# Two-layer attention, convolution and product-key expert retrieval over 512 tokens

A Trainium2 kernel in raw Bass, and a series of changes to it. Each change is traced through the code, then its result is given.

The kernel processes four blocks (two layers, two 256-token halves); each has a mixer (attention, pooling, convolution, projections) and a peer phase that retrieves 16 experts per head for 8 heads. On the tensor, scalar and vector engines `interleave` alternates the peer chunks of block `m` with slices of the mixer of block `m + 1`, weighted by `work`. Vector code routes heads and forms dot products of `gather` rows with `xc` in `hdot`, scalar code turns them into scaled diagonals, and tensor code accumulates expert rows in `ysum`, which `add_tile` adds to `x`. Pool issues the indirect gathers into a ring of `SLOTS` slots, freed by `s_yc`. Mixer matmuls rotate through `BANKS` PSUM banks: `s_ready` marks a job as produced and `s_done` as consumed.

## The inputs

The reference program's inputs, by name, type and shape:

~~~text
x: float32 [1, 512, 1024]
norm1_g: float32 [2, 1024]
w_in: float32 [2, 1024, 2304]
w_pool: float32 [2, 4, 64, 64]
swa_q_norm: float32 [2, 64]
swa_k_norm: float32 [2, 64]
swa_sinks: float32 [2, 4]
conv_w: float32 [2, 3, 256]
diff_q_norm: float32 [2, 32]
diff_k_norm: float32 [2, 32]
lam_q1: float32 [2, 32]
lam_k1: float32 [2, 32]
lam_q2: float32 [2, 32]
lam_k2: float32 [2, 32]
out_norm_g: float32 [2, 1024]
w_out: float32 [2, 1024, 1024]
norm2_g: float32 [2, 1024]
w_query: float32 [2, 1024, 2048]
sub_keys: float32 [2, 2, 128, 128]
peer_u: float32 [2, 16384, 1024]
peer_v: float32 [2, 16384, 1024]
~~~

## The kernel

This version passes the check below. Parts that the changes do not touch are left out, as marked.

~~~python
import math
from contextlib import ExitStack
from itertools import chain as chain_of
import numpy as np
import concourse.bass as bass
from concourse import mybir
DEPTH, SEQ, DM = 2, 512, 1024
P = 128
HALF = 256
TT = HALF // P
NBLK = 2 * DEPTH
KD = DM // P
EPS = 1e-6
PAD = 16
HEADS, TOPK, NKEYS = 8, 16, 128
CH = 4
CHUNKS = HEADS * TT * TOPK // CH
SLOTS = 9
NDIAG = 4
WS = 4
BIG = 3.0e38
MASK = -1.0e30
ZQB, ZKB, ZQD, ZKD = (0, 1), 2, (3, 4), (5, 6)
NORMED = 7
ZP, ZH, ZG, ZC = (7, 8), (9, 12), (10, 13), (11, 14)
NZ = 15
NV = 3
AHEAD = (4, 2)
MEANS_AT, CONV_AT = (2, 4), (6, 8)
POOL_AT = 9
WBLOCKS = NZ + NV + 8 + 16
ITEMS = 16
YORDER = (4, 5, 0, 1, 2, 3, 6, 7)
SP_G1, SP_G2, SP_OG, SP_QKG, SP_CONV, SP_SINK, SP_LAM = 0, 8, 16, 24, 31, 37, 41
SP_N = SP_LAM + 128
CC_ID, CC_O64, CC_O32, CC_DB, CC_DD, CC_IOTA, CC_INVW, CC_CORR, CC_SLI, CC_EPS, CC_ID64 = (
    0, 128, 256, 384, 640, 1152, 1168, 1170, 1202, 1206, 1207)
QUAD = 64
CC_N = CC_ID64 + QUAD
def slope(h):
    return 2.0 ** -(h + 1)
def lam_init(layer):
    return 0.8 - 0.6 * float(np.exp(-0.3 * layer))
def layout_jobs(half):
# ... lines 45 to 69 left out
    for i in range(16):
        jobs.append((("q", i), "act", NZ + NV + 8 + i))
        if i % 2:
            jobs.append((("sk", 0, i // 2), "act", None))
    jobs += [(("sk", 1, h), "act", None) for h in range(HEADS)]
    return jobs
JOBS = [layout_jobs(half) for half in range(2)]
NJOBS = len(JOBS[0])
JOB_AT = [{name: n for n, (name, _, _) in enumerate(jobs)} for jobs in JOBS]
JOB_BY = {name: by for name, by, _ in JOBS[0]}
JOBS_OF = {by: sum(b == by for _, b, _ in JOBS[0]) for by in ("act", "dve")}
JOB_NTH = [{name: sum(b == by for _, b, _ in jobs[:n + 1]) for n, (name, by, _) in enumerate(jobs)} for jobs in JOBS]
W_JOB = {w: name for name, _, w in JOBS[0] if w is not None}
BANKS = 6
def work(half):
    return ([9, 6, 6] + [8] * (NORMED + NV) + [6] + [11] * 8 + [12 if half else 10] * (ITEMS - 7)
            + [10] * (8 - ITEMS + POOL_AT) + [8] * 8 + [9, 6, 6] + [8, 8, 2] * HEADS + [3] * 4)
SLICES = len(work(0))
TAIL = 3 * (HEADS - 1) + 4
def item(a, t0):
    swa = a < 8
    t, h = t0 + a % 8 // 4, a % 4
    return swa, t, h, (max(t - 1, 0) if swa else 0)
def build(nc, x_d, wall_d, small_d, consts_d, g2b_d, late_d, uv_d, out_d):
    f32, u32 = mybir.dt.float32, mybir.dt.uint32
    ALU, ACT, AX = mybir.AluOpType, mybir.ActivationFunctionType, mybir.AxisListType.X
    ctx = ExitStack()
    with ctx:
        def sb(name, *shape, dt=f32):
            return ctx.enter_context(nc.sbuf_tensor(name, [P, *shape], dt))
        def sem(name):
            return ctx.enter_context(nc.semaphore(name))
        x = sb("x", SEQ // P, DM)
        gather = sb("gather", SLOTS, 2 * DM)
        xnT = sb("xnT", KD, HALF)
        shared = sb("shared", 16 * HALF + 512)
# ... lines 106 to 140 left out
        scratch = sb("scratch", 768)
        hot = scratch[:, 0:512].rearrange("p (k a) -> p k a", a=TOPK)
        sc2 = scratch[:, 512:768].rearrange("p (c k) -> p c k", c=2)
        pool_sum = scratch[:, 0:2 * (PAD + HALF)].rearrange("p (i t) -> p i t", i=2)
        cand = sb("cand", TOPK, TOPK)
        cand2 = sb("cand2", TOPK, TOPK)
        best_v = sb("best_v", TOPK)
        best_p = sb("best_p", TOPK, dt=u32)
        pos_u = sb("pos_u", 2, TOPK, dt=u32)
        pos_f = sb("pos_f", 2, TOPK)
        ij = sb("ij", 2, TOPK)
        idx = sb("idx", 2, TOPK, dt=u32)
        neg_best = sb("neg_best", 1)
        gate_e = sb("gate_e", TOPK)
        gate_s = sb("gate_s", 2)
        gate = sb("gate", 2, TOPK)
        hdot = sb("hdot", 2, CH)
        gel = sb("gel", 2, CH)
        amp = sb("amp", 2, CH)
        diag = sb("diag", NDIAG, QUAD)
        bank = [ctx.enter_context(nc.psum_tensor(f"bank{i}", [P, 512], f32)) for i in range(BANKS)]
        ysum = ctx.enter_context(nc.psum_tensor("ysum", [P, DM], f32))
        s_const = sem("s_const")
        s_late = sem("s_late")
        s_g2b = sem("s_g2b")
        s_xin = [sem(f"s_xin{t}") for t in range(TT)]
        s_xrest = sem("s_xrest")
        s_w = [sem(f"s_w{i}") for i in range(WS)]
        s_ready = sem("s_ready")
        s_done = {"act": sem("s_done_act"), "dve": sem("s_done_dve")}
        s_prep = sem("s_prep")
# ... lines 172 to 196 left out
        def ready(eng, m, name):
            eng.wait_ge(s_ready, m * NJOBS + JOB_AT[m % 2][name] + 1)
        def done(eng, m, name):
            by = JOB_BY[name]
            eng.wait_ge(s_done[by], m * JOBS_OF[by] + JOB_NTH[m % 2][name])
        def bank_of(m, name):
            return bank[(m * NJOBS + JOB_AT[m % 2][name]) % BANKS]
# ... lines 204 to 208 left out
        CONSTS = 16 * 2
        def zcol(layer, first):
            return small[:, layer, first:first + 1]
        def z_home(i, half):
            c = half * HALF
            if i == ZKB:
                return kB[:, c:c + HALF]
            if i in ZKD:
                return kD[:, i - ZKD[0], c:c + HALF]
            if i in ZP:
                return pT[:, i - ZP[0], PAD + c:PAD + c + HALF]
            order = ZQB + ZQD + ZH + ZG + ZC
            return zt[:, order.index(i), :]
        def head_start(mixer, ran=0):
            for _ in range(SLICES - TAIL - ran):
                next(mixer)
            return mixer
        def interleave(m, mixer, peer, first, slices_first=False):
            slices = work((m + 1) % 2) if m + 1 < NBLK else []
            rest = mixer(m + 1) if m + 1 < NBLK else iter(())
            if m == 0:
                slices = [3] * 3 + work(0)[SLICES - TAIL + 3:] + slices
                rest = chain_of(first, rest)
            ran, spent, total = 0, 0, sum(slices)
            for c in range(CHUNKS):
                if not slices_first:
                    next(peer)
                while ran < len(slices) and spent * (CHUNKS - 2) < (c + 1) * total:
                    next(rest)
                    spent += slices[ran]
                    ran += 1
                if slices_first:
                    next(peer)
            for _ in peer:
                pass
            for _ in rest:
                pass
        block = ctx.enter_context(nc.Block())
        @block.sync
        def _(sp):
# ... lines 249 to 253 left out
            def load_w(n):
                m, b = divmod(n, WBLOCKS)
                if n >= WS:
                    pm, pb = divmod(n - WS, WBLOCKS)
                    ready(sp, pm, W_JOB[pb])
                sp.dma_start(w[:, n % WS, :, :], wall_d[m // 2, b]).then_inc(s_w[n % WS], 16)
# ... lines 260 to 264 left out
            for n in range(WS, NBLK * WBLOCKS):
# ... lines 266 to 270 left out
                if m and m % 2 == 0 and b == NZ + NV + 12:
                    sp.wait_ge(s_h, (m - 1) * CHUNKS + CHUNKS // 2 + 1)
                    sp.dma_start(g2b[:, :], g2b_d[m // 2]).then_inc(s_g2b, 16)
            first = SEQ // P * (DEPTH - 1)
            for t in range(SEQ // P):
                sp.wait_ge(s_x, first + t + 1)
                sp.dma_start(out_d[t * P:(t + 1) * P, :], x[:, t, :]).then_inc(s_out, 16)
            sp.wait_ge(s_out, 16 * (SEQ // P))
        @block.gpsimd
        def _(pool):
            for m in range(NBLK):
                for head in range(TT * HEADS):
                    g = m * TT * HEADS + head
                    pool.wait_ge(s_idx, g + 1)
                    for k in range(TOPK):
                        n = g * TOPK + k
                        if n >= SLOTS:
                            pool.wait_ge(s_yc, n - SLOTS + 1)
                        pool.indirect_dma_start(
                            gather[:, n % SLOTS, :], None, uv_d[m // 2],
                            bass.IndirectOffsetOnAxis(ap=idx[:, g % 2, k:k + 1], axis=0)
                        ).then_inc(s_g[n % SLOTS], 16)
        def mixer_pe(pe, m):
            layer, half = divmod(m, 2)
            t0 = half * TT
            def start(name):
                n = m * NJOBS + JOB_AT[half][name]
                if n >= BANKS:
                    pm, pj = divmod(n - BANKS, NJOBS)
                    done(pe, pm, JOBS[pm % 2][pj][0])
                return bank_of(m, name)
            def weights(b):
                n = m * WBLOCKS + b
                pe.wait_ge(s_w[n % WS], 16 * (n // WS + 1))
                return w[:, n % WS, :, :]
            def transposes(kind, which):
                yield
                for t in range(TT):
                    pe.wait_ge(s_xn, 4 * m + which + t + 1)
                    for h in range(2):
                        ps = start((kind, t, h))
                        for k in range(4):
                            d = 4 * h + k
                            mm = nc.tensor.transpose(ps[:, k * P:(k + 1) * P], xn[:, t, d * P:(d + 1) * P], ident)
                        mm.then_inc(s_ready, 1)
                    yield
            def project(name, b):
                wt = weights(b)
                ps = start(name)
                for d in range(KD):
                    mm = nc.tensor.matmul(ps[:, 0:HALF], wt[:, d, :], xnT[:, d, :], start=d == 0, stop=d == KD - 1)
                mm.then_inc(s_ready, 1)
            if m == 0:
                pe.wait_ge(s_const, CONSTS)
            yield from transposes("xT", 0)
            done(pe, m, ("xT", TT - 1, 1))
            for i in range(NORMED + NV):
                if i < NORMED:
                    project(("z", i), i)
                else:
                    wt = weights(i)
                    ps = start(("v", i - NORMED))
                    for t in range(TT):
                        for d in range(KD):
                            mm = nc.tensor.matmul(ps[:, t * P:(t + 1) * P], xnT[:, d, t * P:(t + 1) * P], wt[:, d, :],
                                                  start=d == 0, stop=d == KD - 1)
                    mm.then_inc(s_ready, 1)
                if 0 < i <= NORMED:
                    ps = start(("n", i - 1))
                    pe.wait_ge(s_sq, 15 * m + i)
                    nc.tensor.matmul(ps[:, 0:HALF], ones64 if i - 1 <= ZKB else ones32, sq[:, (15 * m + i - 1) % 2, :],
                                     start=True, stop=True).then_inc(s_ready, 1)
# ... lines 343 to 345 left out
            def sum_squares(n):
                ps = start(("y", n))
                pe.wait_ge(s_sq, 15 * m + NORMED + n + 1)
                nc.tensor.matmul(ps[:, 0:HALF], ones64, sq[:, (15 * m + NORMED + n) % 2, :], start=True, stop=True)\
                    .then_inc(s_ready, 1)
            def attn_scores(a):
                swa, t, h, k0 = item(a, t0)
                tq, keys = (t - t0) * P, slice(k0 * P, (t + 1) * P)
                for mp in range(1 if swa else 2):
# ... lines 355 to 358 left out
                    else:
                        row = 64 * (h % 2) + 32 * mp
                        rows = slice(row, row + 32)
                        q, k = zt[rows, 2 + h // 2, tq:tq + P], kD[rows, h // 2, keys]
                    nc.tensor.matmul(ps[:, 0:(t + 1 - k0) * P], q, k, start=True, stop=True).then_inc(s_ready, 1)
            pe.wait_ge(s_nrm, 15 * m + NORMED)
            for a in range(ahead):
                attn_scores(a)
            yield
            for a in range(ITEMS + 1):
                if a < ITEMS:
                    swa, t, h, k0 = item(a, t0)
                    ps = start(("t", a))
                    pe.wait_ge(s_pw, ITEMS * m + a + 1)
                    for b in range(t + 1 - k0):
                        mm = nc.tensor.transpose(ps[:, b * P:(b + 1) * P], at[:, a % ahead, 0, b * P:(b + 1) * P], ident)
                    mm.then_inc(s_ready, 1)
                    if a + ahead < ITEMS:
                        attn_scores(a + ahead)
                if a:
# ... lines 379 to 384 left out
                    for b in range(n):
                        mm = nc.tensor.matmul(ps[rows, 0:P], vAll[:, k0 + b, col:col + 64],
                                              ptb[:, (a - 1) % ahead, b * P:(b + 1) * P], start=b == 0, stop=b == n - 1)
                    mm.then_inc(s_ready, 1)
                if a < NZ - NORMED:
                    project(("z", NORMED + a), NV + NORMED + a)
                if a == POOL_AT:
                    pe.wait_ge(s_late, 16 * (layer + 1))
                    for j in range(2):
                        ps = start(("pool", j))
                        pe.wait_ge(s_pd, 2 * m + j + 1)
                        nc.tensor.matmul(ps[:, 0:HALF], wpool[:, j, :], pd[:, j, :], start=True, stop=True)\
                            .then_inc(s_ready, 1)
# ... lines 398 to 400 left out
            for n in range(ITEMS - POOL_AT, 8):
                sum_squares(n)
                yield
            pe.wait_ge(s_nrm, 15 * m + 13)
            for i in range(8):
                wt = weights(NZ + NV + i)
                ps = start(("out", i))
                for t in range(TT):
                    for n, c in enumerate(YORDER):
                        if i == t == 0 and n == 6:
                            pe.wait_ge(s_nrm, 15 * m + 15)
                        mm = nc.tensor.matmul(ps[:, t * P:(t + 1) * P], yT[:, c, t * P:(t + 1) * P], wt[:, c, :],
                                              start=n == 0, stop=n == 7)
                mm.then_inc(s_ready, 1)
                yield
            yield from transposes("x2T", 2)
            done(pe, m, ("x2T", TT - 1, 1))
            def key_scores(t, h):
                ps = start(("sk", t, h))
                done(pe, m, ("q", 2 * h + 1))
                for k in range(2):
                    hc = 2 * h + k
                    mm = nc.tensor.matmul(ps[:, k * P:(k + 1) * P], qT[:, hc, t * P:(t + 1) * P],
                                          skt[:, k, :], start=True, stop=True)
                mm.then_inc(s_ready, 1)
            for i in range(16):
                project(("q", i), NZ + NV + 8 + i)
                yield
                if i % 2:
                    key_scores(0, i // 2)
                    yield
            for h in range(HEADS):
                key_scores(1, h)
                if h % 2:
                    yield
        def chunk_pe(pe, c):
            for j in range(CH):
                n = c * CH + j
                k = n % (HEADS * TOPK)
                if k == 0 and n:
                    pe.wait_ge(s_x, n // (HEADS * TOPK))
                pe.wait_ge(s_dg, n + 1)
                for hf in range(2):
                    for q in range(2):
                        toks, outs = (slice(QUAD * i, QUAD * (i + 1)) for i in (q, hf))
                        mm = nc.tensor.matmul(ysum[outs, q * 512:(q + 1) * 512], diag[toks, n % NDIAG, :],
                                              gather[toks, n % SLOTS, DM + hf * 512:DM + (hf + 1) * 512],
                                              start=k == 0, stop=k == HEADS * TOPK - 1)
                mm.then_inc(s_yc, 1)
        def peer_pe(pe, m):
            for c in range(CHUNKS):
                chunk_pe(pe, m * CHUNKS + c)
                yield
        @block.tensor
        def _(pe):
            first = head_start(mixer_pe(pe, 0))
            for m in range(NBLK):
                interleave(m, lambda n: mixer_pe(pe, n), peer_pe(pe, m), first, slices_first=True)
        def mixer_act(act, m):
            layer, half = divmod(m, 2)
            t0 = half * TT
            mean = 1.0 / DM
            def x_rms(which):
                for t in range(TT):
                    if m == 0 and which == 0:
                        act.wait_ge(s_xin[t], 16)
                    nc.scalar.activation(xn[:, t, :], x[:, t0 + t, :], ACT.Square, accum_out=ss[:, which + t:which + t + 1])\
                        .then_inc(s_actc, 1)
                    actc[0] += 1
                    act.wait_ge(s_actc, actc[0])
                    nc.scalar.activation(sdv[:, which + t:which + t + 1], ss[:, which + t:which + t + 1], ACT.Sqrt,
                                         bias=eps, scale=mean).then_inc(s_sd, 1)
                for _ in range(TT + 1):
                    yield
            def square(n, src):
                nn = 15 * m + n
                if nn >= 2:
                    pm, pn = divmod(nn - 2, 15)
                    ready(act, pm, ("n", pn) if pn < NORMED else ("y", pn - NORMED))
                nc.scalar.activation(sq[:, nn % 2, :], src, ACT.Square).then_inc(s_sq, 1)
            def root(name, n, width):
                nn = 15 * m + n
                ready(act, m, name)
                if nn >= 2:
                    act.wait_ge(s_nrm, nn - 1)
                nc.scalar.activation(sd[:, nn % 2, :], bank_of(m, name)[:, 0:HALF], ACT.Sqrt, bias=eps,
                                     scale=1.0 / width).then_inc(s_done["act"], 1)
            def empty(name, out, in_):
                ready(act, m, name)
                nc.scalar.activation(out, in_, ACT.Copy).then_inc(s_done["act"], 1)
# ... lines 491 to 494 left out
            elif layer:
                act.wait_ge(s_x, 2 * m - 2)
            if m:
                ready(act, m - 1, ("x2T", TT - 1, 1))
# ... lines 499 to 515 left out
            def square_y(n):
                if n in complete:
                    complete[n]()
                square(NORMED + n, yT[:, YORDER[n], :])
# ... lines 520 to 573 left out
            def key_scores(t, h):
                if m:
                    act.wait_ge(s_idx, TT * HEADS * (m - 1) + HEADS * t + h + 1)
                empty(("sk", t, h), scores[:, t, 2 * h:2 * h + 2, :],
                      bank_of(m, ("sk", t, h))[:, 0:2 * NKEYS].rearrange("p (c k) -> p c k", c=2))
            for i in range(16):
                empty(("q", i), qT[:, i, :], bank_of(m, ("q", i))[:, 0:HALF])
                yield
                if i % 2:
                    key_scores(0, i // 2)
                    yield
            for h in range(HEADS):
                key_scores(1, h)
                if h % 2:
                    yield
        def gate_exp(act, g):
            act.wait_ge(s_gm, g + 1)
            nc.scalar.activation(gate_e[:, :], best_v[:, :], ACT.Exp, bias=neg_best[:, :],
                                 accum_out=gate_s[:, 0:1]).then_inc(s_ge, 1)
        def last_diagonals(act, c):
            for j in range(CH):
                n, k = c * CH + j, c % 4 * CH + j
                act.wait_ge(s_hlast, j + 1)
                nc.scalar.activation(gel[:, c % 2, j:j + 1], hdot[:, c % 2, j:j + 1], ACT.Gelu).then_inc(s_gl, 1)
                act.wait_ge(s_gl, c + j + 1)
                nc.scalar.activation(amp[:, c % 2, j:j + 1], gel[:, c % 2, j:j + 1], ACT.Copy,
                                     scale=gate[:, c // 4 % 2, k:k + 1]).then_inc(s_a, 1)
                act.wait_ge(s_a, n + 1)
                act.wait_ge(s_yc, n - NDIAG + 1)
                nc.scalar.activation(diag[:, n % NDIAG, :], ident64, ACT.Copy, scale=amp[:, c % 2, j:j + 1]).then_inc(s_dg, 1)
        def diagonals(act, c):
            act.wait_ge(s_h, c + 1)
            nc.scalar.activation(gel[:, c % 2, :], hdot[:, c % 2, :], ACT.Gelu).then_inc(s_gl, 1)
            act.wait_ge(s_gl, c + 1)
            if c % 4 == 0:
                act.wait_ge(s_gate, c // 4 + 1)
            for j in range(CH):
                k = c % 4 * CH + j
                nc.scalar.activation(amp[:, c % 2, j:j + 1], gel[:, c % 2, j:j + 1], ACT.Copy,
                                     scale=gate[:, c // 4 % 2, k:k + 1]).then_inc(s_a, 1)
            for j in range(CH):
                n = c * CH + j
                act.wait_ge(s_a, n + 1)
                if n >= NDIAG:
                    act.wait_ge(s_yc, n - NDIAG + 1)
                nc.scalar.activation(diag[:, n % NDIAG, :], ident64, ACT.Copy, scale=amp[:, c % 2, j:j + 1]).then_inc(s_dg, 1)
        def peer_act(act, m):
            for c in range(CHUNKS):
                if m * CHUNKS + c == NBLK * CHUNKS - 1:
                    last_diagonals(act, m * CHUNKS + c)
                else:
                    diagonals(act, m * CHUNKS + c)
                g = m * TT * HEADS + c // 4 + 1
                if c % 4 == 1 and g < NBLK * TT * HEADS:
                    gate_exp(act, g)
                yield
        actc = [0]
        s_actc = sem("s_actc")
        @block.scalar
        def _(act):
            mixer = mixer_act(act, 0)
            next(mixer)
            act.wait_ge(s_lsum, 1)
            nc.scalar.activation(lam_e[:, :, :], lam_s[:, :, :], ACT.Exp).then_inc(s_lexp, 1)
            first = head_start(mixer, 1)
            gate_exp(act, 0)
            for m in range(NBLK):
                interleave(m, lambda n: mixer_act(act, n), peer_act(act, m), first)
        V = nc.vector
        chained = [0]
        def chain(dve, ins):
            chained[0] += 1
            ins.then_inc(s_chain, 1)
            dve.wait_ge(s_chain, chained[0])
        def mixer_dve(dve, m):
# ... lines 649 to 665 left out
            def normalise(n, tile, gain):
                nn = 15 * m + n
                done(dve, m, ("n", n) if n < NORMED else ("y", n - NORMED))
                chain(dve, V.reciprocal(sd[:, nn % 2, :], sd[:, nn % 2, :]))
                V.scalar_tensor_tensor(tile, tile, gain, sd[:, nn % 2, :], ALU.mult, ALU.mult).then_inc(s_nrm, 1)
# ... lines 671 to 675 left out
            elif layer:
                dve.wait_ge(s_x, 2 * m - 2)
            yield from normalise_x(0, "xT", SP_G1, [r1[:, t:t + 1] for t in range(TT)])
            for i in range(NORMED + NV):
# ... lines 680 to 684 left out
            def attn_bias(a):
# ... lines 686 to 700 left out
                else:
                    V.tensor_scalar(st[:, s, 2:4], st[:, s, 0:2], -scale, None, ALU.mult).then_inc(s_nb, 1)
            def attn_weights(a):
                swa, t, h, k0 = item(a, t0)
# ... lines 705 to 711 left out
                else:
# ... lines 713 to 715 left out
                    V.scalar_tensor_tensor(at[:, s, 0, 0:cols], at[:, s, 1, 0:cols], st[:, s, 10:11],
                                           at[:, s, 0, 0:cols], ALU.mult, ALU.add).then_inc(s_pw, 1)
            c0 = half * HALF
            def pool_tile(j):
# ... lines 720 to 747 left out
            def conv_tile(j):
                done(dve, m, ("z", ZC[j]))
                hh, gg, cg = (z_home(z[j], half) for z in (ZH, ZG, ZC))
                yc = yT[:, 4 + j, :]
                chain(dve, V.tensor_tensor(cT[:, j, PAD + c0:PAD + c0 + HALF], cg, hh, ALU.mult))
                tap = [cT[:, j, PAD + c0 - 2 + k:PAD + c0 - 2 + k + HALF] for k in range(3)]
                wc = [zcol(layer, SP_CONV + 2 * k + j) for k in range(3)]
                chain(dve, V.tensor_scalar(yc, tap[0], wc[0], None, ALU.mult))
                chain(dve, V.scalar_tensor_tensor(yc, tap[1], wc[1], yc, ALU.mult, ALU.add))
                chain(dve, V.scalar_tensor_tensor(yc, tap[2], wc[2], yc, ALU.mult, ALU.add))
                V.tensor_tensor(yc, yc, gg, ALU.mult).then_inc(s_cv, 1)
            def normalise_y(n):
                normalise(NORMED + n, yT[:, YORDER[n], :], zcol(layer, SP_OG + YORDER[n]))
# ... lines 761 to 782 left out
            for i in range(8):
                ready(dve, m, ("out", i))
                V.tensor_tensor(x[:, t0:t0 + TT, i * P:(i + 1) * P],
                                bank_of(m, ("out", i))[:, 0:HALF].rearrange("p (t c) -> p t c", t=TT),
                                x[:, t0:t0 + TT, i * P:(i + 1) * P], ALU.add).then_inc(s_done["dve"], 1)
                yield
            done(dve, m, ("out", 7))
            yield from normalise_x(2, "x2T", SP_G2, [r2[:, t0 + t:t0 + t + 1] for t in range(TT)])
            for i in range(3 * HEADS + 4):
                yield
        def top16(dve, vals, spare, tv, ti):
            chain(dve, V.max(tv[:, 0:8], vals))
            V.max_index(ti[:, 0:8], tv[:, 0:8], vals)
            chain(dve, V.match_replace(spare, tv[:, 0:8], vals, -BIG))
            chain(dve, V.max(tv[:, 8:16], spare))
            chain(dve, V.max_index(ti[:, 8:16], tv[:, 8:16], spare))
        def route_keys(dve, m, head):
            t, h = divmod(head, HEADS)
            done(dve, m, ("sk", t, h))
            for c in range(2):
                top16(dve, scores[:, t, 2 * h + c, :], sc2[:, c, :], top_v[:, c, :], top_i[:, c, :])
            V.tensor_copy(top_f[:, :, :], top_i[:, :, :])
            chain(dve, V.tensor_tensor(cand[:, :, :], top_v[:, 0, :].unsqueeze(2).to_broadcast([P, TOPK, TOPK]),
                                       top_v[:, 1, :].unsqueeze(1).to_broadcast([P, TOPK, TOPK]), ALU.add))
        def route_experts(dve, m, head):
            g = m * TT * HEADS + head
            flat = lambda c: c[:, :, :].rearrange("p a b -> p (a b)")
            if g:
                dve.wait_ge(s_ge, g)
            top16(dve, flat(cand), flat(cand2), best_v, best_p)
            V.tensor_scalar(neg_best[:, :], best_v[:, 0:1], -1.0, None, ALU.mult).then_inc(s_gm, 1)
            V.tensor_scalar(pos_u[:, 0, :], best_p[:, :], 4, None, ALU.logical_shift_right)
            chain(dve, V.tensor_scalar(pos_u[:, 1, :], best_p[:, :], 15, None, ALU.bitwise_and))
            chain(dve, V.tensor_copy(pos_f[:, :, :], pos_u[:, :, :]))
            both = [P, 2 * TOPK, TOPK]
            chain(dve, V.tensor_tensor(
                hot[:, :, :], pos_f[:, :, :].rearrange("p c k -> p (c k)").unsqueeze(2).to_broadcast(both),
                cc[:, CC_IOTA:CC_IOTA + TOPK].unsqueeze(1).to_broadcast(both), ALU.is_equal))
            hot4 = hot[:, :, :].rearrange("p (c k) a -> p c k a", c=2)
            chain(dve, V.tensor_tensor(hot4, hot4, top_f[:, :, :].unsqueeze(2).to_broadcast([P, 2, TOPK, TOPK]), ALU.mult))
            chain(dve, V.tensor_reduce(ij[:, :, :].rearrange("p c k -> p (c k)"), hot[:, :, :], AX, ALU.add))
            V.scalar_tensor_tensor(idx[:, g % 2, :], ij[:, 0, :], float(NKEYS), ij[:, 1, :], ALU.mult, ALU.add)\
                .then_inc(s_idx, 1)
        def route_gate(dve, m, head):
            g = m * TT * HEADS + head
            dve.wait_ge(s_ge, g + 1)
            if g >= 2:
                dve.wait_ge(s_a, (g - 1) * TOPK)
            chain(dve, V.reciprocal(gate_s[:, 1:2], gate_s[:, 0:1]))
            V.tensor_scalar(gate[:, g % 2, :], gate_e[:, :], gate_s[:, 1:2], None, ALU.mult).then_inc(s_gate, 1)
        def peer_dve(dve, m):
            layer = m // 2
            def add_tile(tg):
                dve.wait_ge(s_yc, (tg + 1) * HEADS * TOPK)
                t = tg % (SEQ // P)
                for q in range(2):
                    for hf in range(2):
                        toks, outs = (slice(QUAD * i, QUAD * (i + 1)) for i in (q, hf))
                        part = x[toks, t, hf * 512:(hf + 1) * 512]
                        e = V.tensor_tensor(part, ysum[outs, q * 512:(q + 1) * 512], part, ALU.add)
                        if q == hf == 1:
                            e.then_inc(s_x, 1)
            per_tile = CHUNKS // TT
            for c in range(CHUNKS):
                cg = m * CHUNKS + c
                t = (m % 2) * TT + c // per_tile
                head = c // 4
                if c % per_tile == 0:
                    if c == 0:
                        done(dve, m, ("out", 7))
                        dve.wait_ge(s_g2b, 16 * (layer + 1))
                    chain(dve, V.scalar_tensor_tensor(xc[:, :], x[:, t, :], r2[:, t:t + 1], g2b[:, :],
                                                      ALU.mult, ALU.mult))
                if cg >= 2:
                    dve.wait_ge(s_gl, cg - 1)
                for j in range(CH):
                    n = cg * CH + j
                    dve.wait_ge(s_g[n % SLOTS], 16 * (n // SLOTS + 1))
                    e = V.tensor_tensor_reduce(out=gather[:, n % SLOTS, 0:DM], in0=gather[:, n % SLOTS, 0:DM],
                                               in1=xc[:, :], scale=1.0, scalar=0.0, op0=ALU.mult, op1=ALU.add,
                                               accum_out=hdot[:, cg % 2, j:j + 1])
                    if cg == NBLK * CHUNKS - 1:
                        e.then_inc(s_hlast, 1)
                    elif j == CH - 1:
                        e.then_inc(s_h, 1)
                if c % per_tile == 0 and cg:
                    add_tile(cg // per_tile - 1)
                nm, nh = divmod(m * TT * HEADS + head + 1, TT * HEADS)
                if nm < NBLK:
                    if c % 4 == 0:
                        route_keys(dve, nm, nh)
                    elif c % 4 == 1:
                        route_experts(dve, nm, nh)
                    elif c % 4 == 3:
                        route_gate(dve, nm, nh)
                yield
            if m == NBLK - 1:
                add_tile(m * TT + 1)
        @block.vector
        def _(dve):
            V.memset(pT[:, :, 0:PAD], 0.0).then_inc(s_prep, 1)
            V.memset(cT[:, :, 0:PAD], 0.0).then_inc(s_prep, 1)
            dve.wait_ge(s_const, CONSTS)
            for layer in range(DEPTH):
                lam = small[:, layer, SP_LAM:SP_LAM + 128].rearrange("p (a b k) -> p a b k", a=2, b=2)
                chain(dve, V.tensor_tensor(lam_t[:, layer, :, :], lam[:, :, 0, :], lam[:, :, 1, :], ALU.mult))
            V.tensor_reduce(lam_s[:, :, :], lam_t[:, :, :, :], AX, ALU.add).then_inc(s_lsum, 1)
            mixer = mixer_dve(dve, 0)
            for _ in range(3):
# ... lines 892 to 896 left out
                og = small[:, layer, SP_OG + 6:SP_OG + 8]
                chain(dve, V.tensor_scalar(og, og, 1.0 - lam_init(layer), None, ALU.mult))
            dve.wait_ge(s_lexp, 1)
            for layer in range(DEPTH):
                chain(dve, V.tensor_tensor(neg_lam[:, layer:layer + 1], lam_e[:, layer, 1:2], lam_e[:, layer, 0:1],
                                           ALU.subtract))
                chain(dve, V.tensor_scalar(neg_lam[:, layer:layer + 1], neg_lam[:, layer:layer + 1],
                                           -lam_init(layer), None, ALU.add))
            first = head_start(mixer, 3)
            route_keys(dve, 0, 0)
            route_experts(dve, 0, 0)
            route_gate(dve, 0, 0)
            for m in range(NBLK):
                interleave(m, lambda n: mixer_dve(dve, n), peer_dve(dve, m), first)
def columns():
    a, qb, kb, vb, h, b, c, qd, kd, vd = np.cumsum([0, 256, 256, 128, 128, 256, 256, 256, 256, 256])
    r = np.arange
    heads = lambda first, hs: np.concatenate([first + 64 * h + r(64) for h in hs])
    tiles = [heads(qb, (0, 2)), heads(qb, (1, 3)), kb + r(128), qd + r(128), qd + 128 + r(128),
             kd + r(128), kd + 128 + r(128), vb + r(128), vd + r(128), vd + 128 + r(128),
             a + r(128), a + 128 + r(128)]
    for j in range(2):
        tiles += [first + 128 * j + r(128) for first in (h, b, c)]
    return np.concatenate(tiles)
def layout_weights(w_in, w_out, w_query):
    both = np.concatenate([w_in[:, :, columns()], w_out, w_query], axis=2)
    tiled = both.reshape(DEPTH, KD, P, WBLOCKS, P)
    return np.ascontiguousarray(tiled.transpose(0, 3, 2, 1, 4))
def layout_small(i):
    out = np.zeros((P, DEPTH, SP_N), np.float32)
    for l in range(DEPTH):
# ... lines 928 to 931 left out
        for n, name in enumerate(["swa_q_norm"] * 2 + ["swa_k_norm"] + ["diff_q_norm"] * 2 + ["diff_k_norm"] * 2):
            g = i[name][l]
            s[:, SP_QKG + n] = np.tile(g, P // g.size)
# ... lines 935 to 964 left out
def kernel(**inputs):
    import concourse.bacc as bacc
    from concourse.bass_utils import run_bass_kernel_spmd as run
    i = {k: np.asarray(v) for k, v in inputs.items()}
# ... lines 969 to 973 left out
    arrays = {
        "x_in": np.ascontiguousarray(i["x"].reshape(SEQ, DM)),
        "weights": layout_weights(i["w_in"], i["w_out"], i["w_query"]),
        "small_in": layout_small(i),
        "consts_in": layout_consts(),
        "g2_rows": np.ascontiguousarray(np.broadcast_to(i["norm2_g"][:, None, :], (DEPTH, P, DM))),
        "late_in": np.ascontiguousarray(np.concatenate([wp, i["sub_keys"].transpose(3, 0, 1, 2)], axis=2).swapaxes(0, 1)),
    }
    for l in range(DEPTH):
        arrays[f"experts{l}"] = np.concatenate([i["peer_u"][l], i["peer_v"][l]], axis=1)
    nc = bacc.Bacc("TRN2", target_bir_lowering=False, num_devices=1)
    aps = [nc.dram_tensor(n, a.shape, mybir.dt.from_np(a.dtype), kind="ExternalInput").ap() for n, a in arrays.items()]
    out = nc.dram_tensor("y_out", (SEQ, DM), mybir.dt.float32, kind="ExternalOutput").ap()
    build(nc, *aps[:6], aps[6:], out)
    r = run(nc, [arrays], core_ids=[0])
    return r.results[0]["y_out"].reshape(1, SEQ, DM)
~~~

## The check

Each version is built for the chip and then run in the instruction-level simulator with its race detector on. The run must end, and the outputs must be finite and agree with the reference within bounds. A version can fail by a data race (a PSUM bank conflict among them), a semaphore race, a deadlock, NaN or inf, wrong values, a read of memory that it has not written, or a refusal by the build. The simulator fills memory that was never written with NaN and refuses most reads of bytes that still belong to an earlier tile.

## Change 1, to the kernel above

~~~diff
--- before.py
+++ after.py
@@ -13,7 +13,8 @@
 EPS = 1e-6
 PAD = 16
 HEADS, TOPK, NKEYS = 8, 16, 128
-CH = 4
+CH = 2
+PH = TOPK // CH
 CHUNKS = HEADS * TT * TOPK // CH
 SLOTS = 9
 NDIAG = 4
@@ -592,12 +593,12 @@
                                  accum_out=gate_s[:, 0:1]).then_inc(s_ge, 1)
         def last_diagonals(act, c):
             for j in range(CH):
-                n, k = c * CH + j, c % 4 * CH + j
+                n, k = c * CH + j, c % PH * CH + j
                 act.wait_ge(s_hlast, j + 1)
                 nc.scalar.activation(gel[:, c % 2, j:j + 1], hdot[:, c % 2, j:j + 1], ACT.Gelu).then_inc(s_gl, 1)
                 act.wait_ge(s_gl, c + j + 1)
                 nc.scalar.activation(amp[:, c % 2, j:j + 1], gel[:, c % 2, j:j + 1], ACT.Copy,
-                                     scale=gate[:, c // 4 % 2, k:k + 1]).then_inc(s_a, 1)
+                                     scale=gate[:, c // PH % 2, k:k + 1]).then_inc(s_a, 1)
                 act.wait_ge(s_a, n + 1)
                 act.wait_ge(s_yc, n - NDIAG + 1)
                 nc.scalar.activation(diag[:, n % NDIAG, :], ident64, ACT.Copy, scale=amp[:, c % 2, j:j + 1]).then_inc(s_dg, 1)
@@ -605,12 +606,12 @@
             act.wait_ge(s_h, c + 1)
             nc.scalar.activation(gel[:, c % 2, :], hdot[:, c % 2, :], ACT.Gelu).then_inc(s_gl, 1)
             act.wait_ge(s_gl, c + 1)
-            if c % 4 == 0:
-                act.wait_ge(s_gate, c // 4 + 1)
+            if c % PH == 0:
+                act.wait_ge(s_gate, c // PH + 1)
             for j in range(CH):
-                k = c % 4 * CH + j
+                k = c % PH * CH + j
                 nc.scalar.activation(amp[:, c % 2, j:j + 1], gel[:, c % 2, j:j + 1], ACT.Copy,
-                                     scale=gate[:, c // 4 % 2, k:k + 1]).then_inc(s_a, 1)
+                                     scale=gate[:, c // PH % 2, k:k + 1]).then_inc(s_a, 1)
             for j in range(CH):
                 n = c * CH + j
                 act.wait_ge(s_a, n + 1)
@@ -623,8 +624,8 @@
                     last_diagonals(act, m * CHUNKS + c)
                 else:
                     diagonals(act, m * CHUNKS + c)
-                g = m * TT * HEADS + c // 4 + 1
-                if c % 4 == 1 and g < NBLK * TT * HEADS:
+                g = m * TT * HEADS + c // PH + 1
+                if c % PH == 2 and g < NBLK * TT * HEADS:
                     gate_exp(act, g)
                 yield
         actc = [0]
@@ -796,11 +797,12 @@
             chain(dve, V.match_replace(spare, tv[:, 0:8], vals, -BIG))
             chain(dve, V.max(tv[:, 8:16], spare))
             chain(dve, V.max_index(ti[:, 8:16], tv[:, 8:16], spare))
-        def route_keys(dve, m, head):
+        def route_keys(dve, m, head, c):
             t, h = divmod(head, HEADS)
             done(dve, m, ("sk", t, h))
-            for c in range(2):
-                top16(dve, scores[:, t, 2 * h + c, :], sc2[:, c, :], top_v[:, c, :], top_i[:, c, :])
+            top16(dve, scores[:, t, 2 * h + c, :], sc2[:, c, :], top_v[:, c, :], top_i[:, c, :])
+            if c == 0:
+                return
             V.tensor_copy(top_f[:, :, :], top_i[:, :, :])
             chain(dve, V.tensor_tensor(cand[:, :, :], top_v[:, 0, :].unsqueeze(2).to_broadcast([P, TOPK, TOPK]),
                                        top_v[:, 1, :].unsqueeze(1).to_broadcast([P, TOPK, TOPK]), ALU.add))
@@ -811,6 +813,8 @@
                 dve.wait_ge(s_ge, g)
             top16(dve, flat(cand), flat(cand2), best_v, best_p)
             V.tensor_scalar(neg_best[:, :], best_v[:, 0:1], -1.0, None, ALU.mult).then_inc(s_gm, 1)
+        def route_index(dve, m, head):
+            g = m * TT * HEADS + head
             V.tensor_scalar(pos_u[:, 0, :], best_p[:, :], 4, None, ALU.logical_shift_right)
             chain(dve, V.tensor_scalar(pos_u[:, 1, :], best_p[:, :], 15, None, ALU.bitwise_and))
             chain(dve, V.tensor_copy(pos_f[:, :, :], pos_u[:, :, :]))
@@ -846,11 +850,13 @@
             for c in range(CHUNKS):
                 cg = m * CHUNKS + c
                 t = (m % 2) * TT + c // per_tile
-                head = c // 4
+                head = c // PH
                 if c % per_tile == 0:
                     if c == 0:
                         done(dve, m, ("out", 7))
                         dve.wait_ge(s_g2b, 16 * (layer + 1))
+                    if cg:
+                        dve.wait_ge(s_h, cg)
                     chain(dve, V.scalar_tensor_tensor(xc[:, :], x[:, t, :], r2[:, t:t + 1], g2b[:, :],
                                                       ALU.mult, ALU.mult))
                 if cg >= 2:
@@ -869,11 +875,14 @@
                     add_tile(cg // per_tile - 1)
                 nm, nh = divmod(m * TT * HEADS + head + 1, TT * HEADS)
                 if nm < NBLK:
-                    if c % 4 == 0:
-                        route_keys(dve, nm, nh)
-                    elif c % 4 == 1:
+                    if c % PH < 2:
+                        for half in ((c % PH,) if cg > 1 else () if cg == 0 else (0, 1)):
+                            route_keys(dve, nm, nh, half)
+                    elif c % PH == 2:
                         route_experts(dve, nm, nh)
-                    elif c % 4 == 3:
+                    elif c % PH == 3:
+                        route_index(dve, nm, nh)
+                    elif c % PH == 6:
                         route_gate(dve, nm, nh)
                 yield
             if m == NBLK - 1:
@@ -903,8 +912,10 @@
                 chain(dve, V.tensor_scalar(neg_lam[:, layer:layer + 1], neg_lam[:, layer:layer + 1],
                                            -lam_init(layer), None, ALU.add))
             first = head_start(mixer, 3)
-            route_keys(dve, 0, 0)
+            route_keys(dve, 0, 0, 0)
+            route_keys(dve, 0, 0, 1)
             route_experts(dve, 0, 0)
+            route_index(dve, 0, 0)
             route_gate(dve, 0, 0)
             for m in range(NBLK):
                 interleave(m, lambda n: mixer_dve(dve, n), peer_dve(dve, m), first)
~~~

The change halves the peer chunk to two experts, replaces the fixed four chunks per head by `PH`, spreads each head's routing over more chunks with a new `route_index`, and adds an `s_h` wait before `xc` is rewritten. Two things are to be checked: whether every `("sk", t, h)` job that `route_keys` awaits can finish without later vector work, and whether `gate` holds the right head when `diagonals` reads it.

`work(0)` lists 71 slices and `TAIL` is 25, so after `head_start` the next three slices are two queries and `key_scores(0, 1)`. In block 0 `total` is 683 and `CHUNKS - 2` is 126. Chunk 0 admits two slices, since 6 * 126 exceeds 683; the third runs after scalar chunk 1, which needs `s_h` 2. The vector stream routes nothing at `cg == 0` and both halves at `cg == 1`, after raising `s_h` to 2. Head 2 is awaited at chunk 8, where the limit 9 * 683 / 126 = 48 exceeds its slice's start, 25; each later head adds 43 against at most 18. Head 0 of blocks 1, 2 and 3 is awaited at chunk 120, with limits 655, 514 and 532 against starts 543, 396 and 414. Heads 1 to 15 of those blocks are awaited after `for _ in rest` has drained their mixer. Every awaited job can finish.

A head g spans eight chunks, so `c // PH` is g and `k` runs over 0 to 15. `diagonals` awaits `s_gate` g + 1 at the head's first chunk. `route_gate` fills head g + 1 at chunk 8g + 6, after awaiting `s_a` 16g, so head g - 1 has finished with that half.

Verdict: it passes the check.

Result: the version passed the check.

## Change 2, to the kernel above

~~~diff
--- before.py
+++ after.py
@@ -15,7 +15,7 @@
 HEADS, TOPK, NKEYS = 8, 16, 128
 CH = 4
 CHUNKS = HEADS * TT * TOPK // CH
-SLOTS = 9
+SLOTS = 10
 NDIAG = 4
 WS = 4
 BIG = 3.0e38
@@ -981,7 +981,7 @@
     }
     for l in range(DEPTH):
         arrays[f"experts{l}"] = np.concatenate([i["peer_u"][l], i["peer_v"][l]], axis=1)
-    nc = bacc.Bacc("TRN2", target_bir_lowering=False, num_devices=1)
+    nc = bacc.Bacc("TRN2", target_bir_lowering=False, num_devices=1, dynamic_dma_scratch_size=4096)
     aps = [nc.dram_tensor(n, a.shape, mybir.dt.from_np(a.dtype), kind="ExternalInput").ap() for n, a in arrays.items()]
     out = nc.dram_tensor("y_out", (SEQ, DM), mybir.dt.float32, kind="ExternalOutput").ap()
     build(nc, *aps[:6], aps[6:], out)
~~~

The change gives the `gather` ring a tenth slot and sets `dynamic_dma_scratch_size` to 4096 when the `Bacc` object is made. Two things are to be checked: whether all SBUF tensors, with the larger `gather`, fit beside the reserved scratch, and whether a scratch of that size holds the descriptors of the indirect DMAs that the `s_yc` waits allow in flight.

One slot of `gather` holds `2 * DM` floats, 8192 bytes per partition, so ten slots take 81920 bytes where nine took 73728. The Trainium skill's page on SBUF gives trn2 224 KiB per partition with 16 KiB set aside for DMA descriptors. A scratch of 4096 bytes hands 12288 bytes back. The kernel above already fits, so the extra 8192 bytes fit with at least 4096 to spare.

Each gather moves 128 rows of 8192 bytes, 1 MiB. The Trainium skill's page on DMA counts nine read and nine write descriptors per engine for a 1 MiB transfer to 128 partitions, 16 bytes each, with the two rings laid over 16 partitions each: 144 bytes per ring partition. `pool.wait_ge(s_yc, n - SLOTS + 1)` holds gather n until product n - 10 is complete. That product followed `s_g`, `s_h`, `s_a` and `s_dg`, so its gather had landed. At most ten are outstanding, 1440 bytes of 4096. Product n - 10 is also the last reader of slot `n % SLOTS`, so the refill is ordered.

Verdict: it passes the check.

Result: the version passed the check.

## Change 3, to the kernel above

This one passes the check and is taken as given; a later change starts from it.

~~~diff
--- before.py
+++ after.py
@@ -80,7 +80,9 @@
 JOBS_OF = {by: sum(b == by for _, b, _ in JOBS[0]) for by in ("act", "dve")}
 JOB_NTH = [{name: sum(b == by for _, b, _ in jobs[:n + 1]) for n, (name, by, _) in enumerate(jobs)} for jobs in JOBS]
 W_JOB = {w: name for name, _, w in JOBS[0] if w is not None}
-BANKS = 6
+BANKS = 4
+SUMS = 2
+ADD_AT = 2
 def work(half):
     return ([9, 6, 6] + [8] * (NORMED + NV) + [6] + [11] * 8 + [12 if half else 10] * (ITEMS - 7)
             + [10] * (8 - ITEMS + POOL_AT) + [8] * 8 + [9, 6, 6] + [8, 8, 2] * HEADS + [3] * 4)
@@ -159,7 +161,7 @@
         amp = sb("amp", 2, CH)
         diag = sb("diag", NDIAG, QUAD)
         bank = [ctx.enter_context(nc.psum_tensor(f"bank{i}", [P, 512], f32)) for i in range(BANKS)]
-        ysum = ctx.enter_context(nc.psum_tensor("ysum", [P, DM], f32))
+        ysum = [ctx.enter_context(nc.psum_tensor(f"ysum{i}", [P, DM], f32)) for i in range(SUMS)]
         s_const = sem("s_const")
         s_late = sem("s_late")
         s_g2b = sem("s_g2b")
@@ -230,10 +232,11 @@
                 slices = [3] * 3 + work(0)[SLICES - TAIL + 3:] + slices
                 rest = chain_of(first, rest)
             ran, spent, total = 0, 0, sum(slices)
+            lead = ADD_AT + 1 if m else 0
             for c in range(CHUNKS):
                 if not slices_first:
                     next(peer)
-                while ran < len(slices) and spent * (CHUNKS - 2) < (c + 1) * total:
+                while ran < len(slices) and spent * (CHUNKS - 2 - lead) < (c + 1 - lead) * total:
                     next(rest)
                     spent += slices[ran]
                     ran += 1
@@ -437,13 +440,14 @@
             for j in range(CH):
                 n = c * CH + j
                 k = n % (HEADS * TOPK)
-                if k == 0 and n:
-                    pe.wait_ge(s_x, n // (HEADS * TOPK))
+                tg = n // (HEADS * TOPK)
+                if k == 0 and tg >= SUMS:
+                    pe.wait_ge(s_x, tg - SUMS + 1)
                 pe.wait_ge(s_dg, n + 1)
                 for hf in range(2):
                     for q in range(2):
                         toks, outs = (slice(QUAD * i, QUAD * (i + 1)) for i in (q, hf))
-                        mm = nc.tensor.matmul(ysum[outs, q * 512:(q + 1) * 512], diag[toks, n % NDIAG, :],
+                        mm = nc.tensor.matmul(ysum[tg % SUMS][outs, q * 512:(q + 1) * 512], diag[toks, n % NDIAG, :],
                                               gather[toks, n % SLOTS, DM + hf * 512:DM + (hf + 1) * 512],
                                               start=k == 0, stop=k == HEADS * TOPK - 1)
                 mm.then_inc(s_yc, 1)
@@ -839,7 +843,7 @@
                     for hf in range(2):
                         toks, outs = (slice(QUAD * i, QUAD * (i + 1)) for i in (q, hf))
                         part = x[toks, t, hf * 512:(hf + 1) * 512]
-                        e = V.tensor_tensor(part, ysum[outs, q * 512:(q + 1) * 512], part, ALU.add)
+                        e = V.tensor_tensor(part, ysum[tg % SUMS][outs, q * 512:(q + 1) * 512], part, ALU.add)
                         if q == hf == 1:
                             e.then_inc(s_x, 1)
             per_tile = CHUNKS // TT
@@ -865,7 +869,7 @@
                         e.then_inc(s_hlast, 1)
                     elif j == CH - 1:
                         e.then_inc(s_h, 1)
-                if c % per_tile == 0 and cg:
+                if c % per_tile == ADD_AT and cg >= per_tile:
                     add_tile(cg // per_tile - 1)
                 nm, nh = divmod(m * TT * HEADS + head + 1, TT * HEADS)
                 if nm < NBLK:
~~~

## Change 4, to the kernel above

~~~diff
--- before.py
+++ after.py
@@ -13,7 +13,8 @@
 EPS = 1e-6
 PAD = 16
 HEADS, TOPK, NKEYS = 8, 16, 128
-CH = 4
+CH = 2
+PH = TOPK // CH
 CHUNKS = HEADS * TT * TOPK // CH
 SLOTS = 9
 NDIAG = 4
~~~

The change sets `CH` to 2, which doubles `CHUNKS`, and defines `PH`, while the chunk arithmetic in the peer functions keeps its literal fours. Two things are to be checked: whether `diagonals` takes for each expert the `gate` half and column of that expert's head, and whether `peer_dve` routes each head once, in step with the `s_idx` counts that the gathers await.

Expert n = 2c + j belongs to head c // 8, column `c % 8 * 2 + j`. `diagonals` uses `k = c % 4 * CH + j`, which stays within 0 to 7, and half `c // 4 % 2`. From chunk 4 on, head 0's experts would take head 1's gates. That is a fault, but chunk 4 is not reached.

`peer_dve` sets `head = c // 4`, so routing also runs twice as fast as the gathers from chunk 4. At chunk 0 it still calls `route_keys(dve, 0, 1)`, which awaits `done(dve, m, ("sk", t, h))` for (0, 1). `head_start` leaves 25 slices; the next three are two queries and `key_scores(0, 1)`, weight 3 each. `total` is 683 and `CHUNKS - 2` is now 126: spent 0 and 3 pass, but 6 * 126 = 756 exceeds 683. Two slices run with chunk 0.

On the scalar engine the third slice follows peer chunk 1, and `diagonals(act, 1)` first awaits `s_h` 2. The vector engine raised `s_h` to 1 in chunk 0 and raises it again only in chunk 1, beyond `route_keys`. Each waits for the other: deadlock.

Verdict: it deadlocks.

Result: the version deadlocked.

~~~text
DeadlockException: Deadlock detected!
simulate(): machine quiescent with 64 timeline(s) still parked — deadlock:
  core 0 I-126: parked on SemWait { wait: SyncWait { sync_type: semaphore, id: 110, ant_name: Some("s_ready"), wait_mode: sem_ge_imm, wait_value: Some(115), wait_reg: None }, receive_overhead_ns: 0 }
  core 0 I-13373: parked on SemWait { wait: SyncWait { sync_type: semaphore, id: 137, ant_name: Some("s_h"), wait_mode: sem_ge_imm, wait_value: Some(2), wait_reg: None }, receive_overhead_ns: 8 }
  core 0 I-13375: parked on DeviceAcquire { device: Engine { engine: Activation, component: WAIT_STAGE }, role: OTHER, parts: DeviceParts { mask: 65535, mode: 0 } }
  core 0 I-13376: parked on DeviceAcquire { device: Engine { engine: Activation, component: WAIT_STAGE }, role: OTHER, parts: DeviceParts { mask: 65535, mode: 0 } }
[cut]
~~~

## Change 5, on top of change 1

~~~diff
--- before.py
+++ after.py
@@ -850,7 +850,7 @@
             for c in range(CHUNKS):
                 cg = m * CHUNKS + c
                 t = (m % 2) * TT + c // per_tile
-                head = c // PH
+                head = c // 4
                 if c % per_tile == 0:
                     if c == 0:
                         done(dve, m, ("out", 7))
~~~

The change computes `head` in `peer_dve` as `c // 4` in place of `c // PH`, and leaves the `c % PH` tests that place the routing steps. Two things are to be checked: whether the successive calls of `route_keys`, `route_experts`, `route_index` and `route_gate` for one head receive the same head number, and whether the `s_ge` and `("sk", t, h)` counts awaited for it are reached.

The routing steps stay at `c % PH` 0 to 3 and 6, while `head` now rises every four chunks. In block 0, chunks 1, 2 and 3 have `head` 0, so keys, experts and index are worked for head 1. At chunk 6, `6 // 4` is 1 and `nh` is 2, so `route_gate(dve, 0, 2)` is called for a head whose experts were never routed. One head's calls do not receive one number, and head 1 gets no gate.

The score job (0, 1) is no obstacle: its slice runs after scalar chunk 1, for which the vector engine has posted `s_h` 2. `route_gate` with g = 2 awaits `s_ge` 3. The scalar engine issued `gate_exp` for head 0 before the blocks and for head 1 at chunk 2, so `s_ge` is 2. `gate_exp` for head 2 comes at chunk 10, since `10 // 8 + 1` is 2.

Before that, `diagonals(act, 7)` awaits `s_h` 8. The vector engine has finished the dot products of chunks 0 to 6, `s_h` 7, and posts the eighth only after `route_gate` returns. The circle closes and the machine deadlocks.

Verdict: it deadlocks.

Result: the version deadlocked.

~~~text
DeadlockException: Deadlock detected!
simulate(): machine quiescent with 40 timeline(s) still parked — deadlock:
  core 0 I-132: parked on SemWait { wait: SyncWait { sync_type: semaphore, id: 110, ant_name: Some("s_ready"), wait_mode: sem_ge_imm, wait_value: Some(120), wait_reg: None }, receive_overhead_ns: 0 }
  core 0 I-13451: parked on SemWait { wait: SyncWait { sync_type: semaphore, id: 137, ant_name: Some("s_h"), wait_mode: sem_ge_imm, wait_value: Some(8), wait_reg: None }, receive_overhead_ns: 8 }
  core 0 I-13453: parked on DeviceAcquire { device: Engine { engine: Activation, component: WAIT_STAGE }, role: OTHER, parts: DeviceParts { mask: 65535, mode: 0 } }
  core 0 I-13454: parked on DeviceAcquire { device: Engine { engine: Activation, component: WAIT_STAGE }, role: OTHER, parts: DeviceParts { mask: 65535, mode: 0 } }
[cut]
~~~

## Change 6, on top of change 3

~~~diff
--- before.py
+++ after.py
@@ -869,7 +869,7 @@
                         e.then_inc(s_hlast, 1)
                     elif j == CH - 1:
                         e.then_inc(s_h, 1)
-                if c % per_tile == ADD_AT and cg >= per_tile:
+                if c % per_tile == 0 and cg:
                     add_tile(cg // per_tile - 1)
                 nm, nh = divmod(m * TT * HEADS + head + 1, TT * HEADS)
                 if nm < NBLK:
~~~

The change moves the `add_tile` call in `peer_dve` from chunk `ADD_AT` to the first chunk of each following tile, keeping two `ysum` accumulators and the `lead` in `interleave`. Two things are to be checked: whether the `s_yc` count awaited in `add_tile` can be reached while the vector engine stands there, and whether each tile is added to `x` exactly once, from the right `ysum`.

`per_tile` is 32, so `add_tile(tg)` now runs at cg = 32(tg + 1) and awaits `s_yc` 128(tg + 1), the products through chunk cg - 1. The scalar engine forms their diagonals on `s_h` cg, posted one vector chunk earlier, on a gate that `route_gate` filled at chunk cg - 5, and on `s_yc` for products of chunk cg - 2. The tensor engine runs the mixer slices through chunk cg - 1 before these products. The vector engine puts each chunk's slices after its peer step, so it has already run the same slices. The tensor engine's own `s_x` wait for tile tg asks for tg - 1, which the add of tile tg - 2 supplied. The count can be reached.

The values of cg from 32 to 224 give tiles 0 to 6, and the closing `add_tile(m * TT + 1)` gives tile 7, eight `s_x` increments in all. Writer and reader both index `ysum[tg % SUMS]`, and tile tg + 2 awaits `s_x` tg + 1 before reusing it. In blocks 1 and 2 the add at chunk 0 precedes the first slices, which `lead` = 3 holds to chunk 3.

Verdict: it passes the check.

Result: the version passed the check.
